# A change to a kernel

A Trainium2 kernel in raw Bass. Each change is traced through the code before it is run; then its result is given, and at the end why.

## The inputs

From the reference program:

~~~python
D_MODEL = 1024
BATCH = 1
SEQ = 512
DEPTH = 2
N_MIXERS = 2
N_HEADS = 16
HEAD_DIM = 64
ATTN_WIDTH = N_HEADS * HEAD_DIM
A_KV_HEADS = 2
A_WINDOW = 128
B_KV_HEADS = 2
CMP_BLOCK = 32
CMP_STRIDE = 16
CMP_HIDDEN = 256
SEL_BLOCK = 64
SEL_TOPK = 16
SEL_LOCAL = 2
B_WINDOW = 512
REL_BUCKETS = 32
REL_MAX_DIST = 1024
D_FF = -(-(8 * D_MODEL) // (3 * 256)) * 256
BLOCK_Q = 128
SEL_QCHUNK = 64
RMS_EPS = 1e-6
NEG_INF = -1e30
FORCE_SCORE = 1e6
N_A_LAYERS = (DEPTH + 1) // 2
N_B_LAYERS = DEPTH // 2
A_QKV_WIDTH = ATTN_WIDTH + 2 * A_KV_HEADS * HEAD_DIM
B_IN_WIDTH = ATTN_WIDTH + 6 * B_KV_HEADS * HEAD_DIM + 3 * N_HEADS
CHUNK = 64
LN_EPS = 1e-5
GMLP_HEADS = 4
GMLP_WIDTH = D_MODEL
GMLP_HEAD_DIM = GMLP_WIDTH // GMLP_HEADS
GMLP_BLOCK = 128
POOL_WINDOWS = (2, 4, 8, 16)
POOL_GROUPS = len(POOL_WINDOWS)
POOL_WIDTH = D_MODEL
POOL_GROUP_DIM = POOL_WIDTH // POOL_GROUPS
EVEN_IN = 3 * GMLP_WIDTH + 2 * POOL_WIDTH
EVEN_MIX = GMLP_WIDTH + POOL_WIDTH
MLA_HEADS = 16
def setup_inputs(seed=0):
    out = dict(first_inputs(seed))
    for name, value in second_inputs(seed + 1).items():
        if name != "x":
            out[name + "_2"] = value
    return out
def setup_inputs(seed=0):
    import zlib
    import numpy as np
    out = dict(_drawn_inputs(seed))
    spreads = {}
    factors = {'attn_norm': 4.768,
     'a_b_qkv': 5.39,
     'a_sinks': 8.0,
     'b_cmp_pos': 4.253,
     'ada_b_2': 8.0,
     'gmlp_norm_g_2': 8.0,
     'gmlp_norm_b_2': 8.0,
     'gmlp_bs_2': 8.0,
     'pool_b_2': 8.0,
     'pool_scale_2': 4.446,
     'mla_q_norm_g_2': 8.0,
     'mla_kv_norm_g_2': 8.0}
    for name, (base, spread) in spreads.items():
        noise = np.random.default_rng([zlib.crc32(name.encode()), seed]).standard_normal(out[name].shape)
        drawn = base * np.exp(spread * noise) if base else spread * noise
        out[name] = jnp.asarray(drawn.astype(out[name].dtype))
    for name, factor in factors.items():
        out[name] = (out[name] * factor).astype(out[name].dtype)
    return out
~~~

## The kernel

This version passes the check below. Parts that the changes do not touch are left out, as marked.

~~~python
from contextlib import ExitStack
import numpy as np
import concourse.bass as bass
from concourse import mybir
F32 = mybir.dt.float32
F32R = mybir.dt.float32r
I32 = mybir.dt.int32
ALU = mybir.AluOpType
ACT = mybir.ActivationFunctionType
AX_X = mybir.AxisListType.X
P = 128
SEQ, D = 512, 1024
DC = D // P
# ... lines 14 to 23 left out
RING = 4
# ... lines 25 to 43 left out
O_H = O_C + 4
O_O = O_H + 33
UNITS = O_O + 16
# ... lines 47 to 75 left out
def build(nc, xT, weights, cols, rows, rel, onehot, w2, posc, ada, ws, bs, pcnt, pos, out):
    ctx = ExitStack()
    with ctx:
# ... lines 79 to 110 left out
        bank = [ctx.enter_context(nc.psum_tensor(f"bank{n}", [P, 512], F32)) for n in range(8)]
# ... lines 112 to 152 left out
        last = mid[:, 16:22, :].rearrange("p a t -> p (a t)")
# ... lines 154 to 181 left out
        hi_done, w_ready, unit_used = sem("hi_done"), sem("w_ready"), sem("unit_used")
# ... lines 183 to 360 left out
        def _(act):
            def split_hi(u, i=0):
                if u >= UNITS:
                    return
                act.wait_ge(raw_in[u % RING], i * 16 + 16 * (u // RING + 1))
                if u >= RING:
                    act.wait_ge(unit_used, i * RING + (u + 1 - RING))
                act.activation(wsp[:, u % RING, 0, :], raw[:, u % RING, :], ACT.Copy).then_inc(hi_done, 1)
# ... lines 369 to 390 left out
            def out_inputs(u0, n, base):
                def head(k, i=0):
                    act.wait_ge(mid_ready, i * RING + (base + k + 1))
                    act.wait_ge(unit_used, i * RING + (u0 + k - 1))
                    act.activation(xk[:, k % 2, 0, :], mid[:, i * RING + k, :], ACT.Copy).then_inc(xk_hi, 1)
                whole = (n - 1) // RING
                with act.Fori(0, whole) as i:
                    for k in range(RING):
                        head(k + 1, i)
                        split_hi(u0 + k + AHEAD, i)
                for k in range(whole * RING, n):
                    if k + 1 < n:
                        head(k + 1)
                    split_hi(u0 + k + AHEAD)
            def ffn(n, u0):
# ... lines 406 to 411 left out
                def pairs(i, modulation, last=False):
                    split_hi(u0 + 3, i)
# ... lines 414 to 417 left out
                    split_hi(u0 + 4, i)
                    split_hi(u0 + 5, i)
# ... lines 420 to 425 left out
                    split_hi(u0 + 6, i)
# ... lines 427 to 436 left out
            split_hi(0)
            scaled_hi("attn0", 0)
            for u in range(1, AHEAD):
                split_hi(u)
# ... lines 441 to 454 left out
            split_hi(A_K + AHEAD)
            split_hi(A_V + AHEAD)
            act.wait_ge(k_raw, 1)
            act.activation(a_ks[0:HD], a_k, ACT.Copy).then_inc(k_hi, 1)
            with act.Fori(0, 2) as i:
                for k in range(RING):
                    split_hi(A_Q + k + AHEAD, i)
# ... lines 462 to 482 left out
            act.wait_ge(unit_used, A_Q + DC)
# ... lines 484 to 493 left out
            for u in range(3, 6):
                split_hi(B_KC + u)
# ... lines 496 to 498 left out
            for u in range(6, 8):
                split_hi(B_KC + u)
# ... lines 501 to 503 left out
            for u in range(8, 11):
                split_hi(B_KC + u)
# ... lines 506 to 508 left out
            for v in range(2):
                for u in range(11 + 4 * v, 15 + 3 * v):
                    split_hi(B_KC + u)
                act.wait_ge(unit_used, B_W1 + 4 * v + 4)
# ... lines 513 to 523 left out
            for s in range(DC + 2):
                if s < DC:
                    split_hi(B_Q + s + AHEAD)
# ... lines 527 to 531 left out
                if s == DC - 1:
                    act.wait_ge(unit_used, B_Q + DC)
# ... lines 534 to 578 left out
            for u in range(8):
                split_hi(E_V + AHEAD + u)
                if u == 4:
                    v_root(0)
            for g in range(4):
                u0 = E_X + 5 * g
                for u in range(2):
                    split_hi(u0 + AHEAD + u)
                if g == 0:
                    v_root(1)
                for e in range(2):
                    split_hi(u0 + AHEAD + 2 + e)
                    act.wait_ge(unit_used, u0 + 3 + e)
                    if g:
                        act.wait_ge(mid_ready, MID_E + 2 * (g - 1) + e + 1)
                    act.activation(tmp[:, e, :], bank[2 + e][:, :], ACT.Silu).then_inc(zb_silu, 1)
                act.wait_ge(pool_x, g + 1)
                act.activation(pooled[:, 0], wsum[(g + 1) % 2][:, :, 16:], ACT.Copy).then_inc(pool_hi, 1)
                for e in range(2):
                    act.wait_ge(sv_mm, 2 * g + e + 1)
                    act.activation(mid[:, 8 + 2 * g + e, :], bank[6 + e][:, :], ACT.Copy).then_inc(sv_ready, 1)
                split_hi(u0 + AHEAD + 4)
            act.dma_start(posi, pos.partition_broadcast(P)).then_inc(pos_in, 16)
            def za(p, i):
                act.wait_ge(unit_used, i * RING + (E_U + 2 * p + 2))
                act.wait_ge(mid_ready, i * 2 + (MID_E + DC + p - 1))
                act.activation(tmp[:, p, :], bank[2 * p + 1][:, :], ACT.Silu).then_inc(za_silu, 1)
            first_input(MID_E)
            with act.Fori(0, DC // 2) as i:
                for p in range(2):
                    split_hi(E_U + AHEAD + 2 * p, i)
                    split_hi(E_U + AHEAD + 2 * p + 1, i)
                    za(p, i)
            out_inputs(E_O, MC, MID_E)
            act.wait_ge(trig_arg, 1)
            act.activation(sinb, arg, ACT.Sin, scale=col("sign")).then_inc(trig_ready, 1)
            act.wait_ge(trig_arg, 2)
            act.activation(cosb, turns, ACT.Sin).then_inc(trig_ready, 1)
            squares(NORM_LN[0])
            modulated_hi(1)
            split_hi(O_C + 3)
            residual_bias(1)
            def latent_square(n):
                k = LATENT[n]
                act.wait_ge(unit_used, O_C + n + 1)
                act.activation(tmp[:, k, :], bank[k][:, :], ACT.Square).then_inc(c_sq, 1)
            latent_square(0)
            latent_square(1)
            split_hi(O_C + 4)
            act.wait_ge(c_mean, 1)
            act.activation(std_kv, bank[5][:, :], ACT.Sqrt, bias=eps[:, 1:2], scale=8.0).then_inc(c_std, 1)
            latent_square(2)
            split_hi(O_C + 5)
            act.wait_ge(c_mean, 2)
            act.activation(stdb[:, :], bank[4][:, :], ACT.Sqrt, bias=eps[:, 1:2], scale=4.0).then_inc(c_std, 1)
            for k in range(2):
                act.wait_ge(c_normed, k + 2)
                act.activation(qcs[:, 0, k, :], qn[k], ACT.Copy).then_inc(qc_hi, 1)
            split_hi(O_C + 6)
            split_hi(O_C + 7)
            def nope_hi(hp):
                for e in range(2):
                    act.wait_ge(uq_mm, hp * 3 + (e + 1))
                    act.activation(qns[:, e, 0, :], bank[e][:, :], ACT.Copy).then_inc(n_hi, 1)
            def keep_latent(hp, u):
                act.wait_ge(lat_mm, hp + 1)
                act.activation(ql[0], bank[4][:, :], ACT.Copy).then_inc(ql_ready, 1)
                act.wait_ge(unit_used, u + 1)
                act.activation(ql[1], bank[5][:, :], ACT.Copy).then_inc(ql_ready, 1)
            def o_exp_of(m, hp):
                b, w = m % 2, P * (m % 4 + 1)
                if m >= 2:
                    act.wait_ge(o_t, hp * 8 + (m - 1))
                act.wait_ge(o_nm, hp * 8 + (m + 1))
                act.activation(o_p[b][:, 0:w], bank[b][:, 0:w], ACT.Exp, scale=QK_SCALE, bias=stat[:, b, 1:2],
                               accum_out=stat[:, b, 2:3]).then_inc(o_exp, 1)
            def o_turn(m, hp):
                b, w = m % 2, P * (m % 4 + 1)
                if m >= 2:
                    act.wait_ge(o_pv, hp * 8 + (m - 1))
                act.wait_ge(o_t, hp * 8 + (m + 1))
                act.activation(o_pt[b][:, 0:w], bank[2 + b][:, 0:w], ACT.Copy).then_inc(o_pt_ready, 1)
            def latent_hi(e, hp):
                act.wait_ge(o_pv, hp * 8 + (4 * e + 4))
                act.activation(ols[:, e, 0, :], bank[4 + e][:, :], ACT.Copy).then_inc(ol_hi, 1)
            def pair_of_heads(hp, last):
                u0 = O_H + 2
                split_hi(u0 + 3, hp)
                for m in range(10):
                    if m >= 2:
# ... lines 669 to 676 stand in the diff
                    act.wait_ge(unit_used, hp * RING + (u0 + e + 1))
                    act.wait_ge(mid_ready, hp * 2 + (MID_O - 1 + e))
                    act.activation(zs[e], bank[6 + e][:, :], ACT.Silu).then_inc(z_ready, 1)
# ... lines 680 to 687 stand in the diff
            act.activation(kvt, bank[6][:, :], ACT.Copy).then_inc(kvt_ready, 1)
            keep_latent(0, O_H + 1)
            with act.Fori(0, PAIRS - 1) as hp:
                pair_of_heads(hp, False)
            pair_of_heads(PAIRS - 1, True)
            act.wait_ge(unit_used, O_O)
            act.wait_ge(unit_used, O_O)
            first_input(MID_O)
            out_inputs(O_O, MC, MID_O)
            squares(NORM_LN[1])
            for j in range(DC):
                act.wait_ge(ln_scaled, j + 1)
                act.activation(hT[:, j, :], hT[:, j, :], ACT.Identity, scale=col("ln_g1", j), bias=col("ln_b1", j)
                               ).then_inc(ln_done, 1)
        @block.tensor
        def _(pe):
            def mm3(dst, w, x, first, last):
                pe.matmul(dst, w[0], x[0], start=first, stop=False)
                pe.matmul(dst, w[0], x[1], start=False, stop=False)
                return pe.matmul(dst, w[1], x[0], start=False, stop=last)
            def tile(u, k, n=P):
                return [wsp[:, u % RING, h, k * P:k * P + n] for h in range(2)]
            def xin(k, sl=slice(0, SEQ)):
# ... lines 711 to 723 stand in the diff
                if n < NORM_FINAL:
                    pe.wait_ge(sq_used, 8 * n + DC - 1)
                    pe.matmul(bank[7][:, :], mean_w[:, :], rstd[:, :], start=True, stop=True).then_inc(sq_used, 1)
                    return
                for j in range(DC):
                    pe.wait_ge(sq_ready, 8 * n + j + 1)
                    pe.matmul(bank[7][:, :], mean_w[:, :], tmp[:, j % 4, :], start=j == 0, stop=j == DC - 1
                              ).then_inc(sq_used, 1)
            def to_tokens(dst, src):
                for blk in range(NB):
                    x = pe.transpose(dst[:, blk * P:blk * P + P], src[:, blk * P:blk * P + P], ident[:, :])
                return x
            def project_out(u0, n, xk_base, free, taken_out, count):
                def unit(k, i=0, last=False):
                    pe.wait_ge(xk_ready, i * RING + (xk_base + k + 1))
                    unit_ready(u0 + k, i)
                    for at, m in enumerate(free + [m for m in range(DC) if m not in free] if k == 0 else range(DC)):
                        if k == 0 and at == len(free):
                            pe.wait_ge(taken_out, count)
                        x = mm3(bank[m][:, :], tile(u0 + k, m), [xk[:, k % 2, h, :] for h in range(2)],
                                k == 0, last)
                        if last and m < DC - 1:
                            x.then_inc(out_ready, 1)
                    x.then_inc(unit_used, 1)
                for k in range(2):
                    unit(k)
                whole = (n - 3) // RING
                with pe.Fori(0, whole) as i:
                    for k in range(2, 2 + RING):
                        unit(k, i)
                for k in range(2 + whole * RING, n):
                    unit(k, 0, k == n - 1)
            def ffn(n, u0):
                pe.wait_ge(res_ready, RES[2 * n + 1])
                for g in range(2):
                    project(u0 + g, bank[g][:, :], norm=2 * n + 1 if g == 0 else None)
                mean_square(2 * n + 1)
                def pair(p, i):
                    for g, free in enumerate((gate_free, up_free)):
                        pe.wait_ge(free, i * 2 + (FC * n + p + 1))
                        project(u0 + 2 * p + g, bank[2 * (p % 2) + g][:, :], i)
                pair(1, 0)
                last = FC // 2 - 2
                with pe.Fori(0, last) as i:
                    pair(2, i)
                    pair(3, i)
                pe.wait_ge(ada_used, PIECES + 32 * (n + 1))
                for j in range(24):
                    x = pe.matmul(bank[6][:, j:j + 1], ada_acc[:, j * P:j * P + P], one[:, 0:1], start=True, stop=True)
                x.then_inc(mod_mm, 1)
                pair(2, last)
                pair(3, last)
                pe.wait_ge(mod_ready, n + 1)
                project_out(u0 + 2 * FC, FC, XK_FFN[n], [4, 5, 6, 7], up_free, 2 + FC * (n + 1))
            pe.wait_ge(rel_in, 32)
            for n in range(4):
                w = BIAS_COLS // 4
                pe.matmul(bank[1 + n][0:HEADS, 0:w], gen[0:33, 0:HEADS], gen[0:33, 16 + w * n:16 + w * n + w],
                          start=True, stop=True).then_inc(brow_mm, 1)
            pe.wait_ge(consts, 6)
            project(A_K, bank[0][:, :], norm=0)
            pe.wait_ge(brow_copied, 4)
            project(A_V, bank[1][:, :])
            mean_square(0)
            with pe.Fori(0, 2) as i:
                for k in range(RING):
                    pe.wait_ge(q_free, i * RING + k + 1)
                    project(A_Q + k, bank[3 + k][:, :], i)
            def a_scores(m, i):
                b, pp, blk = m % 2, m // 4, m % 4
                if blk == 0:
                    pe.wait_ge(qs_ready, i * 4 + (2 * pp + 2))
                if again(i, m):
                    pe.wait_ge(a_s_ready, i * 16 + 2 * (m - 1))
                k0, w = max(blk - 1, 0) * P, (P if blk == 0 else 2 * P)
                for e in range(2):
                    for h in range(2):
                        x = pe.matmul(bank[b][:, e * 256:e * 256 + w], qs[pp][e][h][:, blk * P:blk * P + P],
                                      a_ks[:, pp, k0:k0 + w], start=h == 0, stop=h == 1)
                x.then_inc(a_qk, 1)
# ... lines 804 to 841 left out
            project(B_KC, bank[0][:, :], norm=2)
            project(B_VC, bank[1][:, :])
            mean_square(2)
            for r in range(2):
                project(B_KS + r, bank[2 + r][:, :])
            for r in range(2):
                project(B_VS + r, bank[4 + r][:, :])
            project(B_G, bank[6][:, :])
            for v in range(2):
                pe.wait_ge(cmp_in_ready, v + 1)
                for m in range(16):
                    u = B_W1 + 4 * v + m // 4
                    if m % 4 == 0:
                        unit_ready(u)
                    x = mm3(bank[v][0:62, 0:256], [xgs[:, h, v, m * 62:m * 62 + 62] for h in range(2)],
                            [wsp[:, u % RING, h, (m % 4) * 256:(m % 4) * 256 + 256] for h in range(2)], m == 0, m == 15)
                    if m % 4 == 3:
                        x.then_inc(unit_used, 1)
# ... lines 860 to 899 left out
            for s in range(DC + 1):
                if s < DC:
                    pe.wait_ge(q_free, 8 + s + 1)
                    project(B_Q + s, bank[s % RING][:, :])
# ... lines 904 to 928 left out
            def b_values(m, i):
# ... lines 930 to 934 left out
                dst = bank[6]
                pe.matmul(dst[:, 0:HD], b_pc[pp][:, e, :], vcz[:, blk, pp, :], start=True, stop=True)
                for r in range(2):
                    pe.wait_ge(b_pt_ready, i * 32 + (2 * m + r + 1))
                    for kb in range(blk + 1):
                        x = pe.matmul(dst[:, (1 + r) * HD:(2 + r) * HD], b_pt[b][:, r, kb * P:kb * P + P],
# ... lines 941 to 968 left out
            for n in range(2):
                for q in range(4):
                    u = E_V + 4 * n + q
                    unit_ready(u)
# ... lines 973 to 978 left out
                    x.then_inc(unit_used, 1)
            for g in range(4):
# ... lines 981 to 985 left out
                for e in range(2):
                    project(u0 + e, bank[e][:, :])
                if g:
                    pe.wait_ge(zb_silu, 2 * g)
                for e in range(2):
                    project(u0 + 2 + e, bank[2 + e][:, :])
# ... lines 992 to 997 left out
                for e in range(2):
                    for blk in range(NB):
                        dst = bank[6 + e][:, blk * P:blk * P + P]
                        pe.matmul(dst, vt[:, blk, g, e * P:e * P + P], wsm[:, g, :], start=True, stop=False)
                        x = pe.matmul(dst, one[0:1, :], bsr[0:1, g * P:g * P + P], start=False, stop=True)
                    x.then_inc(sv_mm, 1)
                if g:
                    pe.wait_ge(y_out, 2 * g)
                pe.wait_ge(pool_split, g + 1)
                unit_ready(u0 + 4)
                for e in range(2):
                    for k in range(2):
                        x = mm3(bank[4 + e][:, :], tile(u0 + 4, 2 * k + e), [pooled[:, h, k, :] for h in range(2)],
                                k == 0, k == 1)
                x.then_inc(unit_used, 1)
            pe.wait_ge(x_ready, 8)
            pe.wait_ge(zb_silu, 8)
            with pe.Fori(0, DC // 2) as i:
                for p in range(2):
                    pe.wait_ge(u_out, i * 2 + (p + 1))
                    project(E_U + 2 * p, bank[2 * p][:, :], i)
                    pe.wait_ge(za_silu, i * 2 + (p + 1))
                    project(E_U + 2 * p + 1, bank[2 * p + 1][:, :], i)
            pe.wait_ge(sv_ready, DC)
            pe.wait_ge(y_out, DC)
            project_out(E_O, MC, XK_E, [4, 5, 6, 7], mid_ready, MID_E + MC)
            layer_norm(0)
            pe.wait_ge(ln_cent, DC)
            for n in range(4):
                project(O_C + n, bank[LATENT[n]][:, :], norm=MOD_X[1] if n == 0 else None)
                if n in (1, 2):
                    ks_of, at = (((2,), 5), ((0, 1), 4))[n - 1]
                    pe.wait_ge(c_sq, 2 * n - 1)
                    for k in ks_of:
                        x = pe.matmul(bank[at][:, :], mean_w[:, :], tmp[:, k, :], start=k == ks_of[0],
                                      stop=k == ks_of[-1])
                    x.then_inc(c_mean, 1)
            def queries(hp, u, i):
                unit_ready(u, i)
                for n in range(4):
                    if isinstance(hp, int) and n == 3:
                        pe.wait_ge(kr_ready, 1)
                    for k in range(2):
                        x = mm3(bank[n][:, :], tile(u, 2 * n + k), [qcs[:, h, k, :] for h in range(2)], k == 0, k == 1)
                    x.then_inc(uq_mm if n < 3 else unit_used, 1)
            def latent_queries(hp, u, i):
                pe.wait_ge(n_ready, hp * 2 + 2)
                for e in range(2):
                    x = mm3(bank[4 + e][:, :], tile(u, 2 + e), [qns[:, e, h, :] for h in range(2)], True, True)
                    x.then_inc(unit_used if e else lat_mm, 1)
            def values(hp, u, i, last):
                unit_ready(u, i)
                pe.wait_ge(ol_ready, hp * 2 + 2)
                pe.wait_ge(z_ready, hp * 2 + 2)
                for e in range(2):
                    x = mm3(bank[6 + e][:, :], tile(u, e), [ols[:, e, h, :] for h in range(2)], True, True)
                    x.then_inc(unit_used if last and e else uv_mm, 1)
            def o_scores(m, hp):
                b, e, blk = m % 2, m // 4, m % 4
                if m >= 2:
                    pe.wait_ge(o_exp, hp * 8 + (m - 1))
                w = (blk + 1) * P
                q = slice(blk * P, blk * P + P)
                pe.matmul(bank[b][:, 0:w], ql[e][:, q], kvn[:, 0:w], start=True, stop=False)
                pe.matmul(bank[b][:, blk * P:w], chunk_mask[0:1, 0:P], chunk_mask[0:1, P:2 * P], start=False, stop=False)
                pe.matmul(bank[b][:, 0:w], qr[e * HD:e * HD + HD, q], kr[e * HD:e * HD + HD, 0:w], start=False, stop=True
                          ).then_inc(o_qk, 1)
            def o_transpose(m, hp):
                b, blk = m % 2, m % 4
                if m >= 2:
                    pe.wait_ge(o_pt_ready, hp * 8 + (m - 1))
                pe.wait_ge(o_prob, hp * 8 + (m + 1))
                for kb in range(blk + 1):
                    x = pe.transpose(bank[2 + b][:, kb * P:kb * P + P], o_p[b][:, kb * P:kb * P + P], ident[:, :])
                x.then_inc(o_t, 1)
            def o_latent(m, hp):
                b, e, blk = m % 2, m // 4, m % 4
                pe.wait_ge(o_pt_ready, hp * 8 + (m + 1))
                for kb in range(blk + 1):
                    x = pe.matmul(bank[4 + e][:, blk * P:blk * P + P], kvt[:, kb * P:kb * P + P],
                                  o_pt[b][:, kb * P:kb * P + P], start=kb == 0, stop=kb == blk)
                x.then_inc(o_pv, 1)
            def pair_of_heads(hp, last):
                u0 = O_H + 2
                pe.wait_ge(ql_ready, hp * 2 + 2)
                pe.wait_ge(mid_ready, hp * 2 + MID_O)
                project(u0, bank[6][:, :], hp)
# ... lines 1085 to 1092 stand in the diff
                        o_scores(m, hp)
                    if m >= 3:
                        o_latent(m - 3, hp)
                if last:
                    values(hp, u0 + 2, hp, True)
                else:
                    queries(hp + 1, u0 + 2, hp)
                    values(hp, u0 + 3, hp, False)
                    latent_queries(hp + 1, u0 + 3, hp)
            pe.wait_ge(qc_ready, 2)
            queries(0, O_H, 0)
            for blk in range(NB):
                x = pe.transpose(bank[6][:, blk * P:blk * P + P], kvn[:, blk * P:blk * P + P], ident[:, :])
            x.then_inc(kvt_mm, 1)
            pe.wait_ge(c_std, 2)
            unit_ready(O_H + 1)
            latent_queries(0, O_H + 1, 0)
            pe.wait_ge(kvt_ready, 1)
            with pe.Fori(0, PAIRS - 1) as hp:
                pair_of_heads(hp, False)
            pair_of_heads(PAIRS - 1, True)
            project_out(O_O, MC, XK_O, [0, 1, 2, 3, 4, 5], mid_ready, MID_O + MC)
            layer_norm(1)
        @block.vector
        def _(dve):
            steps = 0
            def step(x):
                nonlocal steps
                x.then_inc(vec_step, 1)
                steps += 1
                dve.wait_ge(vec_step, steps)
            def scaled_lo(n, gain):
                for j in range(DC):
                    dve.wait_ge(xs_hi, 8 * n + j + 1)
                    dve.scalar_tensor_tensor(out=xs[:, 1, j, :], in0=hT[:, j, :], scalar=col(gain, j),
                                             in1=xs[:, 0, j, :].bitcast(F32), op0=ALU.mult, op1=ALU.subtract
                                             ).then_inc(xs_ready, 1)
            def rms(n):
                if n < NORM_FINAL:
                    for j in range(1, DC):
                        dve.wait_ge(sq_ready, 8 * n + j + 1)
                        if j > 1:
                            dve.wait_ge(sq_used, 8 * n + j - 1)
                        dve.tensor_tensor(rstd[:, :], tmp[:, j % 4, :], tmp[:, 0, :] if j == 1 else rstd[:, :], ALU.add
                                          ).then_inc(sq_used, 1)
                dve.wait_ge(std_ready, n + 1)
                dve.reciprocal(rstd[:, :], stdb[:, :]).then_inc(rstd_ready, 1)
                dve.wait_ge(rstd_ready, n + 1)
            def first_input(xk_base):
                dve.wait_ge(xk_hi, xk_base + 1)
                dve.tensor_tensor(xk[:, 0, 1, :], mid[:, 0, :], xk[:, 0, 0, :].bitcast(F32), ALU.subtract
                                  ).then_inc(xk_ready, 1)
            def out_inputs(n, xk_base):
                def rest(k, i=0):
                    dve.wait_ge(xk_hi, i * RING + (xk_base + k + 1))
                    dve.tensor_tensor(xk[:, k % 2, 1, :], mid[:, i * RING + k, :], xk[:, k % 2, 0, :].bitcast(F32),
                                      ALU.subtract).then_inc(xk_ready, 1)
                whole = (n - 1) // RING
                with dve.Fori(0, whole) as i:
                    for k in range(1, 1 + RING):
                        rest(k, i)
                for k in range(1 + whole * RING, n):
                    rest(k)
            def add_out(u0, n, out_base, bias=None, layer=None):
                for m in range(DC):
                    if m < DC - 1:
                        dve.wait_ge(out_ready, out_base + m + 1)
                    else:
                        dve.wait_ge(unit_used, u0 + n)
                    if layer is not None:
                        dve.wait_ge(alpha_done, 8 * layer + m + 1)
                        x = dve.scalar_tensor_tensor(out=hT[:, m, :], in0=bank[m][:, :],
                                                     scalar=modc[:, layer, 16 + m:17 + m], in1=hT[:, m, :],
                                                     op0=ALU.mult, op1=ALU.add)
                    elif bias:
                        x = dve.scalar_tensor_tensor(out=hT[:, m, :], in0=bank[m][:, :], scalar=col(bias, m),
                                                     in1=hT[:, m, :], op0=ALU.add, op1=ALU.add)
                    else:
                        x = dve.tensor_tensor(hT[:, m, :], bank[m][:, :], hT[:, m, :], ALU.add)
                    x.then_inc(res_ready, 1)
            def ffn(n, u0):
                def pair(p, i):
                    dve.wait_ge(unit_used, i * RING + (u0 + 2 * p + 1))
                    dve.tensor_tensor(tmp[:, p, :], bank[2 * p][:, :], rstd[:, :], ALU.mult).then_inc(gate_free, 1)
                    dve.wait_ge(unit_used, i * RING + (u0 + 2 * p + 2))
# ... lines 1178 to 1227 left out
            dve.wait_ge(unit_used, A_K + 1)
# ... lines 1229 to 1233 left out
            dve.wait_ge(unit_used, A_V + 1)
# ... lines 1235 to 1237 left out
            with dve.Fori(0, 2) as i:
                for k in range(RING):
                    c = i * RING + k
                    dve.wait_ge(unit_used, i * RING + (A_Q + k + 1))
# ... lines 1242 to 1314 left out
            for v in range(2):
                dve.wait_ge(unit_used, B_KC + v + 1)
# ... lines 1317 to 1336 left out
            for r in range(2):
                dve.wait_ge(unit_used, B_KS + r + 1)
# ... lines 1339 to 1345 left out
            for r in range(2):
                dve.wait_ge(unit_used, B_VS + r + 1)
                dve.tensor_tensor(b_vf[r], bank[4 + r][:, :], rstd[:, :], ALU.mult).then_inc(v_feat, 1)
            dve.wait_ge(unit_used, B_G + 1)
# ... lines 1350 to 1369 left out
            def b_query(k, i):
                dve.wait_ge(q_ready, i * RING + (DC + k + 1 - RING))
                dve.wait_ge(unit_used, i * RING + (B_Q + k + 1))
# ... lines 1373 to 1498 left out
            for n in range(2):
                dve.wait_ge(unit_used, E_V + 4 * n + 4)
# ... lines 1501 to 1519 left out
            for g, window in enumerate(WINDOWS):
                u0 = E_X + 5 * g
                for e in range(2):
                    dve.wait_ge(unit_used, u0 + e + 1)
# ... lines 1524 to 1531 left out
                dst = wsum[(g + 1) % 2]
                step(dve.tensor_tensor(head16, src[:, :, 16:32],
                                       cnt[:, 16 * g:16 * g + 16].unsqueeze(1).to_broadcast([P, 2, 16]), ALU.mult))
                dve.scalar_tensor_tensor(out=dst[:, :, 32:], in0=src[:, :, 32:], scalar=1.0 / window, in1=xp[:, :, 32:],
                                         op0=ALU.mult, op1=ALU.subtract)
                dve.tensor_tensor(dst[:, :, 16:32], head16, xp[:, :, 16:32], ALU.subtract).then_inc(pool_x, 1)
                dve.wait_ge(pool_hi, g + 1)
                dve.tensor_tensor(pooled[:, 1], dst[:, :, 16:], pooled[:, 0].bitcast(F32), ALU.subtract
                                  ).then_inc(pool_split, 1)
                dve.wait_ge(unit_used, u0 + 5)
# ... lines 1542 to 1554 left out
            for n, (shift, dst) in enumerate(((0.0, arg), (0.25, turns))):
                work = dst
# ... lines 1557 to 1561 left out
                for part in TWO_PI[1:]:
                    step(dve.scalar_tensor_tensor(out=work, in0=whole, scalar=-part, in1=work, op0=ALU.mult, op1=ALU.add))
# ... lines 1564 to 1567 left out
            with dve.Fori(0, DC // 2) as i:
                for p in range(2):
                    a = mid[:, i * 2 + (8 + p), :]
                    dve.wait_ge(unit_used, i * RING + (E_U + 2 * p + 1))
# ... lines 1572 to 1592 left out
            dve.wait_ge(unit_used, O_C + 4)
# ... lines 1594 to 1603 left out
            def rotate(hp, u):
                dve.wait_ge(unit_used, u + 1)
# ... lines 1606 to 1625 left out
            def pair_of_heads(hp, last):
# ... lines 1627 to 1637 left out
                for e in range(2):
                    if last and e:
                        dve.wait_ge(unit_used, hp * RING + (u0 + 3))
# ... lines 1641 to 1653 left out
            add_out(O_O, MC, 35, layer=1)
# ... lines 1655 to 1699 left out
        last = [uv[:, h - 2], uv[:, h - 1]] if h else [np.zeros((P, 2 * P), np.float32)]
# ... lines 1701 to 1759 left out
~~~

## The check

Each version is built for the chip and then run in the instruction-level simulator with its race detector on. The run must end, and the outputs must be finite and agree with the reference within bounds. A version can fail by a data race, a semaphore race, a deadlock, NaN or inf, wrong values, a read of memory that it has not written, or a refusal by the build. The simulator fills memory that was never written with NaN and refuses most reads of bytes that still belong to an earlier tile. The race detector takes semaphore waits and drains, with what follows from them, as order. Queue order serves between TensorE's matmuls and transposes, except in the row-tile case below; on another engine it does not order a compute instruction's write after an earlier compute instruction's read, whatever the distance. It also counts as data races, when nothing orders them, two engines on one PSUM bank and 32-partition quadrant, reads included; two matmuls from different row tiles of one tiling mode into one bank and quadrant; and two Pool instructions in which different Q7 cores both read or both write the same 16 partitions, the cores being counted from each operand's start partition. A wait on an engine's compute instruction covers its earlier compute instructions. Most reads of SBUF or PSUM bytes last written under another tensor's name are refused, padding included.

## Change 1, to the kernel above

~~~diff
--- before.py
+++ after.py
@@ -669,8 +669,8 @@
                         o_turn(m - 2, hp)
                     if m < 8:
                         o_exp_of(m, hp)
-                    if m in (0, 1):
-                        split_hi(u0 + 4 + m, hp)
+                    if m == 0:
+                        split_hi(u0 + 4, hp)
                     if m == 8:
                         latent_hi(0, hp)
                 for e in range(2):
@@ -680,8 +680,9 @@
                 latent_hi(1, hp)
                 if not last:
                     nope_hi(hp + 1)
+                    split_hi(u0 + 5, hp)
+                    keep_latent(hp + 1, hp * RING + (u0 + 3))
                     split_hi(u0 + 6, hp)
-                    keep_latent(hp + 1, hp * RING + (u0 + 3))
             nope_hi(0)
             split_hi(O_C + 8)
             act.wait_ge(kvt_mm, 1)
@@ -711,13 +712,15 @@
                 return [xs[:, h, k, sl] for h in range(2)]
             def unit_ready(u, i=0):
                 pe.wait_ge(w_ready, i * RING + (u + 1))
-            def project(u, dst, i=0, norm=None):
-                unit_ready(u, i)
-                for k in range(DC):
+            def project(u, dst, i=0, norm=None, part=range(DC)):
+                if 0 in part:
+                    unit_ready(u, i)
+                for k in part:
                     if norm is not None:
                         pe.wait_ge(xs_ready, 8 * norm + k + 1)
                     x = mm3(dst, tile(u, k), xin(k), k == 0, k == DC - 1)
-                x.then_inc(unit_used, 1)
+                if DC - 1 in part:
+                    x.then_inc(unit_used, 1)
             def mean_square(n):
                 if n:
                     pe.wait_ge(res_ready, RES[n])
@@ -1085,8 +1088,10 @@
                 pe.wait_ge(r_ready, hp + 1)
                 o_scores(0, hp)
                 o_scores(1, hp)
-                project(u0 + 1, bank[7][:, :], hp)
+                project(u0 + 1, bank[7][:, :], hp, part=range(4))
                 for m in range(2, 11):
+                    if m in (5, 9):
+                        project(u0 + 1, bank[7][:, :], hp, part=range(m // 4 * 2 + 2, m // 4 * 2 + 4))
                     if m < 10:
                         o_transpose(m - 2, hp)
                     if m < 8:
~~~

### Trace

1. The hunks.
 - ACT, m loop of `pair_of_heads`: the splits at m = 0 and m = 1 become `split_hi(u0 + 4, hp)` at m = 0 only. This touches wsp hi slots, hi_done and the unit_used waits.
 - ACT, tail of the pair: under `if not last:`, `split_hi(u0 + 5, hp)` is added after `nope_hi`, and `split_hi(u0 + 6, hp)` moves below `keep_latent`.
 - PE, `project`: gains `part`. `unit_ready` is called only with k = 0 in the part, and the unit_used increment comes only with k = 7.
 - PE, `pair_of_heads`: the projection of u0+1 into bank 7 is cut into k = 0..3, then pieces at m = 5 and m = 9.

2. Do the PE pieces cover k = 0..7 once each? The first is `range(4)`. For m = 5, 5//4*2 = 2, giving `range(4, 6)`. For m = 9, 9//4*2 = 4, giving `range(6, 8)`. Together that is eight steps. `k == 0` starts the group and `k == DC - 1` stops it. `if 0 in part` waits once and `if DC - 1 in part` increments once. Other callers use the default `range(DC)`, so x is always bound and their behaviour is unchanged.

3. Does the open group in bank 7 survive the instructions between its pieces? `o_scores` writes banks 0 and 1, `o_transpose` banks 2 and 3, and `o_latent` banks 4 and 5. None of them starts a group in bank 7. The Trainium skill says a first matmul clears written bits only within its own 2 KiB bank and the quadrants it writes, so the partial sum continues to accumulate. The reader, `act.activation(zs[e], bank[6 + e]...)` with e = 1, waits for unit_used u0+2, which now arrives after k = 7. The order holds.

4. Is the weight slot of u0+1 kept long enough? Its next writer is `split_hi(u0 + 5, hp)`, which waits on unit_used at `u + 1 - RING` = u0+2. That is exactly the increment after the m = 9 piece. The lo half's writer and the raw loads stand in unprinted lines, so nothing is claimed for them here.

5. Could a non-last pair hang? For hp = 0, u0 = O_H+2.
 - ACT splits u0+3 first, waiting for unit_used u0, which was reached at O_H+1's latent queries. At m = 0 it splits u0+4, waiting for u0+1 from `project(u0, ...)`, which comes before the scores.
 - The ACT turns need `o_t` and `o_qk`-derived signals. PE gives these between the pieces with no new wait, since the later pieces skip `unit_ready`.
 - After the loop, ACT waits for u0+1 and u0+2 for z. PE has gone through m = 9, so both arrive. `latent_hi(1)` needs o_pv 8, which comes from m = 10.
 - PE then runs `queries(hp + 1, u0 + 2)` with a unit split in advance, and `values` and `latent_queries` on u0+3, split at the pair's start.
 - `keep_latent` waits for unit_used u0+4, which that latent query provides. Nothing there needs u0+6, so placing its split below is harmless.

6. Does the next pair find its units? Its u0 is the old u0+4, its u0+1 is the old u0+5 and its u0+2 is the old u0+6. All three are split before the pair begins, and its own `split_hi(u0 + 3)` gives the fourth. Trips hp = 1..6 repeat this with 4 added. Per non-last pair the splits are u0+3, u0+4, u0+5 and u0+6, in rising order, four each as before.

7. The last pair is hp = PAIRS-1. `O_O = O_H + 33` and two preamble units, with four units per full pair and three in the last, give 2 + 4·(PAIRS-1) + 3 = 33, so PAIRS = 8. Hence u0 + 28 = O_H+30. The old code split O_H+33, +34 and +35, that is O_O, O_O+1 and O_O+2. The new code splits O_O at the start and O_O+1 at m = 0. The split of u0+5 now lies inside `if not last:`, so O_O+2 is not split in the pair.

8. Does anything later split O_O+2? After `pair_of_heads(PAIRS - 1, True)` come two waits for O_O, `first_input(MID_O)` and `out_inputs(O_O, MC, MID_O)`. The last of these begins with `split_hi(u0 + k + AHEAD)` at k = 0. AHEAD is fixed by the printed handover after E: `out_inputs(E_O, MC, MID_E)` is followed by `split_hi(O_C + 3)`, so it ended at O_C+2 and AHEAD is 3. The first split there is O_O+3. Unit O_O+2 is therefore skipped. `first_input` is unprinted on ACT, but the same helper precedes the E loops, whose splits start at `E_U + AHEAD`, so it holds no split of its own.

9. What follows from one missing split? Each split adds one to hi_done. Up to O_O+1 the total is O_O+2. The split of O_O+3 raises it to O_O+3, the value that unit O_O+2 should have given. From there each total is one behind its unit. `if u >= UNITS: return` stops the splits past O_O+15, so the final total is UNITS-1.

10. Who feels the shortage? PE calls `unit_ready(u0 + k, i)`, waiting for w_ready ≥ u+1 for every unit up to O_O+15. The producer of w_ready is left out. The names and the two-half layout make it the lo split gated on hi_done. If it waits for a count of u+1, lo(O_O+2) passes on the next unit's increment and takes the stale hi half of O_O-2. Later ones pass one split late, because `split_hi(u + 1)` needs only unit_used u-2. The last, O_O+15, needs hi_done = UNITS, which never comes. PE then waits for w_ready UNITS, and `add_out` on DVE waits for unit_used O_O+16.

11. Could something report earlier than that hang? The lo split of O_O+2 reads `raw` in slot (O_O+2)%4. The only printed wait on that arrival is `act.wait_ge(raw_in[u % RING], ...)` inside the missing call. If the lo engine has no raw_in wait of its own and nothing else orders that read after the DMA, it is a data race ahead of the hang. Its wait lines are unprinted, so this remains possible only. Stale hi with lo = raw - hi would also blur values, but no result is compared if the run never ends.

12. Weighing. The interleaved projection is sound in bank, slot and wait. The fault is the u0+5 split placed under `if not last`, which leaves hi_done one short for the final projection. The forecast is a hang at the last output unit, with a data race on raw as the nearest alternative.

Verdict before the run: it deadlocks (chance of passing: 3 in 100).

### Result

The version deadlocked.

~~~text
DeadlockException: Deadlock detected!
simulate(): machine quiescent with 45 timeline(s) still parked — deadlock:
  core 0 I-11782: parked on SemWait { wait: SyncWait { sync_type: semaphore, id: 122, ant_name: Some("out_ready"), wait_mode: sem_ge_imm, wait_value: Some(36), wait_reg: None }, receive_overhead_ns: 11 }
  core 0 I-2729: parked on SemWait { wait: SyncWait { sync_type: semaphore, id: 218, ant_name: Some("ln_cent"), wait_mode: sem_ge_imm, wait_value: Some(9), wait_reg: None }, receive_overhead_ns: 8 }
  core 0 I-416: parked on SemWait { wait: SyncWait { sync_type: semaphore, id: 220, ant_name: Some("ln_done"), wait_mode: sem_ge_imm, wait_value: Some(1), wait_reg: None }, receive_overhead_ns: 0 }
  core 0 I-485: parked on SemWait { wait: SyncWait { sync_type: semaphore, id: 111, ant_name: Some("hi_done"), wait_mode: sem_ge_imm, wait_value: Some(294), wait_reg: None }, receive_overhead_ns: 35 }
  core 0 I-8553: parked on SemWait { wait: SyncWait { sync_type: semaphore, id: 112, ant_name: Some("w_ready"), wait_mode: sem_ge_imm, wait_value: Some(294), wait_reg: None }, receive_overhead_ns: 29 }
[cut]
~~~

## Trying a fix

Steps 7 to 10 found it. I-8553 awaits `w_ready` 294 and I-485 `hi_done` 294, likely UNITS; I-11782's `out_ready` 36 is `add_out`'s first wait. The list is cut. The repair must split O_O+2 in the last pair, between O_O+1 and O_O+3.

~~~diff
--- before.py
+++ after.py
@@ -681,5 +681,6 @@
                 if not last:
                     nope_hi(hp + 1)
-                    split_hi(u0 + 5, hp)
+                split_hi(u0 + 5, hp)
+                if not last:
                     keep_latent(hp + 1, hp * RING + (u0 + 3))
                     split_hi(u0 + 6, hp)
~~~

Non-last pairs keep the change's instruction order. The last pair now splits O_O+2 after `latent_hi(1, hp)`; its wait, unit_used O_O-1, is met by the projection piece at m = 9, so no cycle arises. `hi_done` then reaches UNITS, and each unit gets its own increment. The hang may have hidden a fault in the final projection, but its other lines are those of the passing version, so a pass is expected. Chance of passing: 93 in 100.

The patched version passed the check.

The pass confirms that the moved condition cures the fault: every pair, the last included, now splits `u0 + 5`. It was not run on a chip. Non-last pairs keep their order, so nothing of the change is given up. The "must" before the patch is too strict about the place: a split of O_O+2 after the last pair, ahead of `out_inputs`, would also come between O_O+1 and O_O+3 and give the same count. The 294 as UNITS stays likely, since lines that fix O_C are left out. The projection pieces passed together; none was tested alone.

## Why change 1 failed

The deciding rule comes from the code: a wait above every increment that will be issued never ends. Each split adds one to `hi_done`, and a unit left out is not made up later, because the calls after it go by unit number. Before change 1 the m = 1 call, `split_hi(u0 + 4 + m, hp)`, ran in every pair, the last one included, and that protected the final projection. A chip would hang as well (not run).

The trace in hindsight. The forecast was right, by the right cause. Steps 7 to 9 decided it.

Step 10 is false in "`add_out` on DVE waits for unit_used O_O+16". At m = 0 it waits for `out_base + m + 1` = 36 on `out_ready`; the unit_used wait stands only at m = 7.

Step 8 says that `out_inputs` "begins with" its split; `head(k + 1, i)` comes before it, though O_O+3 is still the first unit split there.

Step 10 guessed the lo split's gating, whose lines are left out; the parked `hi_done` wait supports it. Step 8 inferred AHEAD = 3 from a handover, and step 11 rested on left-out raw waits. The result reports a deadlock and no race. The patched version has the split, with its `raw_in` wait, so step 11's possible race is gone from there.

To carry over. When a split or other counted producer call moves under a last-iteration condition, list the unit numbers of the final trip and of the code after it, and check that every unit is produced exactly once.
